# A change to a kernel

A Trainium2 kernel in raw Bass. Each change is traced through the code before it is run; then its result is given, and at the end why.

## The inputs

From the reference program:

~~~python
D_MODEL = 1024
BATCH = 1
SEQ = 256
DEPTH = 1
DEC_BATCH = 1
DEC_SEQ = 64
PAST_LEN = 512
CHUNK = 64
N_META = 16
N_HEADS = 8
N_KV = 2
Q_PER_KV = N_HEADS // N_KV
HEAD_DIM = 64
D_ATTN = N_HEADS * HEAD_DIM
D_KV = N_KV * HEAD_DIM
WINDOW = 128
WIN_CHUNKS = WINDOW // CHUNK
ROPE_DIM = HEAD_DIM // 4
ROPE_THETA = 500000.0
D_RNN = D_MODEL
N_RNN_BLOCKS = 8
RNN_BLOCK = D_RNN // N_RNN_BLOCKS
CONV_W = 4
LRU_C = 8.0
N_GROUPS = 4
EXPERTS_PER_GROUP = 4
N_EXPERTS = N_GROUPS * EXPERTS_PER_GROUP
TOP_K_INNER = 2
D_EXPERT = 512
ALPHA = (2 * DEPTH) ** 0.25
BETA = (8 * DEPTH) ** -0.25
LN_EPS = 1e-5
D_IN = D_ATTN + 2 * D_KV + 2 * D_RNN + 2 * D_MODEL
IN_SPLITS = (D_ATTN, D_ATTN + D_KV, D_ATTN + 2 * D_KV, D_ATTN + 2 * D_KV + D_RNN, D_ATTN + 2 * D_KV + 2 * D_RNN)
kernel_name = 'hybrid_swa_sink_rglru_hmoe_stream_step'
~~~

The reference program's inputs, by name, type and shape:

~~~text
x_prompt: float32 [1, 256, 1024]
x_sample: float32 [1, 64, 1024]
cache_meta_k: float32 [1, 1, 16, 2, 64]
cache_meta_v: float32 [1, 1, 16, 2, 64]
cache_win_k: float32 [1, 1, 128, 2, 64]
cache_win_v: float32 [1, 1, 128, 2, 64]
state_conv: float32 [1, 1, 3, 1024]
state_h: float32 [1, 1, 1024]
meta_tokens: float32 [16, 1024]
ln_in_g: float32 [1024]
ln_in_b: float32 [1024]
w_in: float32 [1, 1024, 4864]
b_gate: float32 [1, 2048]
attn_sinks: float32 [1, 8]
conv_w: float32 [1, 4, 1024]
conv_b: float32 [1, 1024]
w_rg_a: float32 [1, 8, 128, 128]
b_rg_a: float32 [1, 1024]
w_rg_x: float32 [1, 8, 128, 128]
b_rg_x: float32 [1, 1024]
lru_lambda: float32 [1, 1024]
w_branch_attn: float32 [1, 512, 1024]
w_branch_rnn: float32 [1, 1024, 1024]
w_out: float32 [1, 1024, 1024]
ln1_g: float32 [1, 1024]
ln1_b: float32 [1, 1024]
w_group: float32 [1, 1024, 4]
b_group: float32 [1, 4]
w_router: float32 [1, 1024, 4, 4]
b_router: float32 [1, 4, 4]
w_gate: float32 [1, 16, 1024, 512]
w_up: float32 [1, 16, 1024, 512]
w_down: float32 [1, 16, 512, 1024]
ln2_g: float32 [1, 1024]
ln2_b: float32 [1, 1024]
~~~

## The kernel

This version passes the check below. Parts that the changes do not touch are left out, as marked.

~~~python
from contextlib import ExitStack
import numpy as np
import concourse.bass as bass
from concourse import mybir
F32 = mybir.dt.float32
F32R = mybir.dt.float32r
I32 = mybir.dt.int32
ALU = mybir.AluOpType
ACT = mybir.ActivationFunctionType
AX_X = mybir.AxisListType.X
P = 128
D = 1024
KD = D // P
SEQ, DEC, META = 256, 64, 16
NTOK = SEQ + DEC
NALL = NTOK + META
CHUNK, WIN = 64, 128
NH, NKV, HD = 8, 2, 64
# ... lines 19 to 28 left out
NE = NG * EPG
FE = 512
KF = FE // P
# ... lines 32 to 35 left out
TW = TP + GAP + DEC
XPAD = TW + GAP
FIRST, REST = 64, 32
CAP = FIRST + REST
LEVELS = NTOK // CAP
NOV = 2 * NTOK // (CAP + 1)
NITEM = NE + NOV
# ... lines 43 to 46 left out
PIECE = KD * P
U_QKV, U_XR, U_GR, U_GATE, U_PROJ, U_OUT = 0, 3, 7, 11, 19, 27
NUNIT = 31
AHEAD = 4
# ... lines 51 to 59 left out
def const_layout():
    cols, at = {}, 0
# ... lines 62 to 64 left out
        cols[name] = (at, at + n)
# ... lines 66 to 104 left out
class Ring:
# ... lines 106 to 108 left out
    def bank(self, name):
# ... lines 110 to 126 left out
    def f_full(self, name):
        return self.sems(name)[0]
    def f_free(self, name):
        return self.sems(name)[1]
class Steps:
    def __init__(self, eng, sem):
        self.eng, self.sem, self.n = eng, sem, 0
    def __call__(self, inst):
        inst.then_inc(self.sem, 1)
# ... lines 136 to 186 left out
def build(nc, t, outs):
    (y_prompt, y_sample, meta_k, meta_v, win_k, win_v, conv_p, h_p, new_k, new_v, conv_s, h_s) = outs
    with ExitStack() as ctx:
        def sb(name, shape, dt=F32):
            return ctx.enter_context(nc.sbuf_tensor(name, shape, dt))
        def sem(name):
            return ctx.enter_context(nc.semaphore(name))
        EXP = KD * FE + KD * FE + KF * D
        HALF_Z = KD // 2 * (NALL + META)
        with ExitStack() as under:
            def lower(name, n, dt=F32R):
                return under.enter_context(nc.sbuf_tensor(name, [P, n], dt))
# ... lines 199 to 203 left out
            lower("under_rest", EXP - (RING + 2) * UNIT - HALF_Z + 3 * D, F32)
            z_high = lower("z_high", 2 * HALF_Z)
            rnn_low = lower("rnn_low", KD * NTOK)
            attn_low = lower("attn_low", 4 * NTOK)
            lower("under_merged", KD * NTOK + 160, F32)
# ... lines 209 to 216 stand in the diff
        work = sb("work", [P, NWORK])
        gb = sb("norm_rows", [P, 2, D])
        const = sb("const", [P, NCONST])
        small = sb("small", [P, 900])
# ... lines 221 to 225 left out
            def take(self, *dims):
                n = int(np.prod(dims))
                ap = self.t[:, self.at:self.at + n]
                self.at += n
                assert self.at <= self.end, (self.at, self.end)
                if len(dims) == 2:
                    ap = ap.rearrange("p (a b) -> p a b", b=dims[1])
                if len(dims) == 3:
                    ap = ap.rearrange("p (a b c) -> p a b c", b=dims[1], c=dims[2])
                return ap
        def cst(name):
            return const[:, CC[name][0]:CC[name][1]]
        ident, before, ones = cst("ident"), cst("before"), cst("ones")
# ... lines 239 to 264 left out
        high = [high_t[:, i * PIECE:(i + 1) * PIECE].rearrange("p (k n) -> p k n", n=P) for i in range(AHEAD)]
        low = [low_t[:, i * UNIT:(i + 1) * UNIT].rearrange("p (k n) -> p k n", n=2 * P) for i in range(RING)]
        raw = [ring[i].rearrange("p (k n) -> p k n", n=2 * P) for i in range(RING)]
        w_gate = [slots[:, i * EXP:i * EXP + KD * FE].rearrange("p (k f) -> p k f", f=FE) for i in range(3)]
        w_up = [slots[:, i * EXP + KD * FE:i * EXP + 2 * KD * FE].rearrange("p (k f) -> p k f", f=FE)
                for i in range(3)]
        w_down = [slots[:, i * EXP + 2 * KD * FE:(i + 1) * EXP].rearrange("p (k f) -> p k f", f=D)
                  for i in range(3)]
        area = Area(work, 0, NWORK)
        rows = area.take(3, D)
# ... lines 275 to 281 left out
        ea = Area(work, 3 * D, NWORK)
        ea.take(2 * 2 * 512 + 6 * NTOK)
        own = [own_t[:, 2 * i:2 * i + 2, :] for i in range(3)]
        slot_rows, same = ea.take(2, NTOK), ea.take(NTOK)
        w_table = ea.take(3, NITEM)
# ... lines 287 to 294 stand in the diff
        rnn_h = z_high[:, 0:KD * NTOK].rearrange("p (k n) -> p k n", n=NTOK)
        rnn_l = rnn_low[:, :].rearrange("p (k n) -> p k n", n=NTOK)
        attn_h = attn_high[:, :].rearrange("p (k n) -> p k n", n=NTOK)
        attn_l = attn_low[:, :].rearrange("p (k n) -> p k n", n=NTOK)
# ... lines 299 to 309 left out
        sp4, nsp4 = sm.take(KD), sm.take(KD)
        sp_t = [sm.take(KD) for _ in range(6)]
        mx, m_c, nm, es, rs, dn, rd = [sm.take(2, 4) for _ in range(7)]
        wr = sb("router", [P, KD, 20])
# ... lines 314 to 320 stand in the diff
        place, slot_f = sm.take(12), sm.take(6)
        exi, exo = rt.take(15), rt.take(15)
        g_top, tie_top = rt.take(3), rt.take(3)
        top = [rt.take(3) for _ in range(2)]
        g_hot, e_sel = rt.take(3, 4), rt.take(3, 4)
        hot = [rt.take(3, 4) for _ in range(2)]
        cross = rt.take(3, 4, 4)
        e_hot = [rt.take(3, NE) for _ in range(2)]
        rank, level, past = (rt.take(3, NE) for _ in range(3))
        spot = rt.take(2, 3 * NE).rearrange("p w (j e) -> p w j e", e=NE)
        e_pick = rt.take(2, 6 * NE).rearrange("p w (k j e) -> p w k j e", j=3, e=NE)
        count_e, ov, ov_end, base = (rt.take(NE) for _ in range(4))
        ov_cmp, ov_exp = rt.take(NOV, NE), rt.take(NOV)
# ... lines 334 to 336 left out
        banks = [ctx.enter_context(nc.psum_tensor(f"bank{i}", [P, 512], F32)) for i in range(8)]
        names_m, names_s = pe_fills()
        M = Ring(banks[0:4], [sem(f"m_full{i}") for i in range(4)], [sem(f"m_free{i}") for i in range(4)], names_m)
        S = Ring(banks[4:8], [sem(f"s_full{i}") for i in range(4)], [sem(f"s_free{i}") for i in range(4)], names_s)
        TB, HB, SUM, TH, YB, BB = banks[0:2], banks[2], banks[3:5], banks[5], banks[6], banks[7]
        REST_SUM = [SUM, SUM, [TH, BB]]
# ... lines 343 to 379 left out
        chosen = sem("chosen")
# ... lines 381 to 389 left out
        ha_full, ha_tanh, ha_half, ha_made = [sem(f"ha_{n}") for n in ("full", "tanh", "half", "made")]
        hta_full, hta_made = sem("hta_full"), sem("hta_made")
        ya_full, high_y, low_y = sem("ya_full"), sem("y_high_made"), sem("y_low_made")
        hb_full, hb_tanh, hb_half, hb_made = [sem(f"hb_{n}") for n in ("full", "tanh", "half", "made")]
        htb_full, htb_made = sem("htb_full"), sem("htb_made")
        yb_full, high_yb, low_yb = sem("yb_full"), sem("y_rest_high_made"), sem("y_rest_low_made")
        la_full, la_tanh, la_half, la_made = [sem(f"last_hidden_{n}") for n in ("full", "tanh", "half", "made")]
        lt_full, lt_made, ly_full = [sem(f"last_{n}") for n in ("turned", "turned_made", "down")]
        high_ly, low_ly = sem("last_high_made"), sem("last_low_made")
# ... lines 399 to 410 left out
        def rest_words(eng, i):
            return word(eng, i + W_REST, 1), word(eng, i + W_BEFORE, NE)
        LAST = NE - 1
# ... lines 414 to 430 left out
        def high_of(eng, n):
            u, ks, cols = piece_of(n)
# ... lines 433 to 437 left out
            nc.scalar.copy(high[n % AHEAD][:, ks, :], raw[u % RING][:, ks, cols]).then_inc(high_made, 1)
        def low_of(eng, n):
            u, ks, cols = piece_of(n)
# ... lines 441 to 450 left out
        def _(sp):
# ... lines 452 to 458 left out
            def unit(u):
# ... lines 460 to 469 left out
                elif u < U_OUT:
                    mp, kind = divmod(u - U_PROJ, 2)
                    cols = slice(256 * mp, 256 * mp + 256)
# ... lines 473 to 646 left out
        def _(pe):
            pe.wait_ge(const_in, 16)
            def transpose_rows(kind, j, n):
                for h in range(2):
                    b = S.claim(pe, (kind, j, h))
                    for k in range(4):
                        kk = 4 * h + k
                        mm = nc.tensor.transpose(b[:, k * P:k * P + n], rows[0:n, j, kk * P:kk * P + P], ident[0:n, 0:n])
                    mm.then_inc(S.f_full((kind, j, h)), 1)
            def parts(n):
                u, _, cols = piece_of(n)
# ... lines 658 to 669 left out
            for j, u in QKV_ORDER:
# ... lines 671 to 682 left out
                for k in range(KD):
# ... lines 684 to 686 left out
                    mm = nc.tensor.matmul(b[0:n, 0:256], zl[k // 4][:, k % 4, z], wh[:, k, :], start=False, stop=(k == KD - 1))
                mm.then_inc(M.f_full(("qkv", j, u)), 1)
            pe.wait_ge(vec_in, 128)
            b = S.claim(pe, "vec")
            nc.tensor.transpose(b[:, 0:NVEC], vrow[0:NVEC, :], ident[0:NVEC, 0:NVEC]).then_inc(S.f_full("vec"), 1)
            def chan_split(n, rhs):
# ... lines 693 to 696 left out
                for k in range(kk):
# ... lines 698 to 701 left out
                    mm = nc.tensor.matmul(o, wl[:, k, :], xh, start=False, stop=(k == kk - 1))
                mm.then_inc(M.f_full(chan_of(n)), 1)
# ... lines 704 to 708 left out
            for j in range(3):
                n = OUT_ROWS[j]
                b = M.claim(pe, ("QT", j))
                for c in range(4):
                    mm = nc.tensor.transpose(b[:, c * P:c * P + n], qkv[0:n, j, c * P:c * P + P], ident[0:n, 0:n])
                mm.then_inc(M.f_full(("QT", j)), 1)
            b = M.claim(pe, "KT")
            for j in range(3):
                n = TILE_ROWS[j]
                mm = nc.tensor.transpose(b[:, P * j:P * j + n], qkv[0:n, j, NH * HD:NH * HD + P], ident[0:n, 0:n])
            mm.then_inc(M.f_full("KT"), 1)
# ... lines 720 to 723 left out
            nc.tensor.transpose(b[:, P:P + DEC + META], kS[0:DEC + META, :], ident[0:DEC + META, 0:DEC + META])\
                .then_inc(M.f_full("KS"), 1)
            pe.wait_ge(rg_in, 32)
            for c in range(KD):
                pe.wait_ge(conv_made, c + 1)
                for w, kind in enumerate("ri"):
                    b = M.claim(pe, (kind, c))
                    nc.tensor.matmul(b[:, 0:TW], w_rg[:, w, c, :], xc[:, c, :], start=True, stop=True)\
                        .then_inc(M.f_full((kind, c)), 1)
            def scores(c):
                for half in range(2):
                    pair = (half, 2 + half)
                    into = [S.claim(pe, ("S", c, g)) for g in pair]
                    rows_of = [slice(HD * kv, HD * kv + HD) for kv in range(NKV)]
                    q = [qT[hp, c, P * half:P * half + P] for hp in rows_of]
                    if c < 4:
# ... lines 740 to 742 left out
                        for kv, hp in enumerate(rows_of):
                            nc.tensor.matmul(into[kv][:, hi - lo:hi - lo + META], q[kv], kT[hp, NTOK:NALL], start=True, stop=True)\
                                .then_inc(S.f_full(("S", c, pair[kv])), 1)
                    else:
                        for kv, hp in enumerate(rows_of):
                            nc.tensor.matmul(into[kv][:, 0:WIN + DEC + META], q[kv], kTs[hp, :], start=True, stop=True)\
                                .then_inc(S.f_full(("S", c, pair[kv])), 1)
            def turn_probs(c):
                blocks = chunk_blocks(c)
                pe.wait_ge(prob_ready, c + 1)
                for i, (at, n) in enumerate(blocks):
                    b = M.claim(pe, ("PT", c, i))
                    for g in range(4):
                        mm = nc.tensor.transpose(b[0:n, g * P:g * P + P], prob[c % 2][:, g, at:at + n], ident)
                    mm.then_inc(M.f_full(("PT", c, i)), 1)
            def attend(c):
# ... lines 759 to 764 left out
                for i, (at, n) in enumerate(blocks):
                    for kv in range(NKV):
# ... lines 767 to 772 left out
                        mm = nc.tensor.matmul(b[HD * kv:HD * kv + HD, 0:2 * P], v, pT[0:n, i, 2 * P * kv:2 * P * kv + 2 * P],
                                              start=(i == 0), stop=(i == len(blocks) - 1))
                mm.then_inc(M.f_full(("PV", c)), 1)
# ... lines 776 to 804 left out
            nc.tensor.transpose(b[0:64, 0:P], stage, ident).then_inc(S.f_full("tail"), 1)
            pe.wait_ge(merge_made, KD)
            def logits(j):
# ... lines 808 to 814 left out
                return nc.tensor.matmul(b[0:n, 20 * j:20 * j + 20], ones[0:1, 0:n], br[:, :], start=False, stop=True)
            for kind, j in OUT_ORDER:
# ... lines 817 to 826 left out
                for h in range(2):
                    b = S.claim(pe, ("out", j, h))
                    for q in range(2):
# ... lines 830 to 832 left out
                        for k in range(KD):
                            mm = nc.tensor.matmul(b[0:n, 256 * q:256 * q + 256], merged[:, k, P * j:P * j + n], w[:, k, :],
                                                  start=(k == 0), stop=(k == KD - 1))
                    mm.then_inc(S.f_full(("out", j, h)), 1)
# ... lines 837 to 849 stand in the diff
                for j in range(3):
                    mm = nc.tensor.matmul(b[0:CAP, 0:NITEM], rank_hot[:, k, CAP * j:CAP * j + CAP], item_hot[:, k, NITEM * j:NITEM * j + NITEM],
                                          start=(k == 0 and j == 0), stop=(k == 1 and j == 2))
            mm.then_inc(S.f_full("index"), 1)
            pe.wait_ge(route_done, 1)
            pe.wait_ge(spread, 1)
            for k, b in enumerate((YB, BB)):
                nc.tensor.matmul(b[:, 0:NTOK], ones, diag[:, 3 * k:3 * k + 3, :].rearrange("p j n -> p (j n)")[:, 0:NTOK], start=True, stop=True)\
                    .then_inc(slots_full, 1)
            def turn(i, s, n):
                pe.wait_ge(xg_in[s], 16 * (n + 1))
                wait_past(pe, xt_made, i)
                cols = xg[s][0:CAP, :].rearrange("c (p k) -> c k p", k=KD)
                for h in range(2):
                    for k in range(4):
                        mm = nc.tensor.transpose(TB[h][:, k * CAP:k * CAP + CAP], cols[:, 4 * h + k, :], ident[0:CAP, 0:CAP])
                mm.then_inc(xt_full, 1)
            def tiles(bank, cols, lhsT, rhs, kk, m):
                for k in range(kk):
                    for j in range(P // m):
                        mm = nc.tensor.matmul(bank[m * j:m * j + m, cols], lhsT(k), rhs(k, j), start=(k == 0), stop=(k == kk - 1))
# ... lines 871 to 880 stand in the diff
            def add(i, s, j):
                if j == 0:
                    pe.wait_ge(low_y, i + 1)
                    pe.wait_ge(own_made, i + 1)
                wait_past(pe, sum_free, 3 * i + j)
                add_tile(SUM, own_first(s), y_parts, j).then_inc(sum_full, 1)
            def hidden(item, s, n, full, between=None):
                pe.wait_ge(xt_made, item + 1)
                pe.wait_ge(g_in[s], 16 * (n + 1))
                tiles(HB, slice(0, 256), lambda k: xT[s][:, k, 0:FIRST],
                      lambda k, j: w_gate[s][:, k, 256 * j:256 * j + 256], KD, FIRST)
# ... lines 892 to 894 left out
                tiles(HB, slice(256, 512), lambda k: xT[s][:, k, 0:FIRST],
                      lambda k, j: w_up[s][:, k, 256 * j:256 * j + 256], KD, FIRST).then_inc(full, 1)
                if between is not None:
                    add(*between, 1)
            def down(i, s, n):
# ... lines 900 to 902 left out
                tiles(YB, slice(0, 512), lambda k: hT_a[:, P * (k % 2) + FIRST * (k // 2):P * (k % 2) + FIRST * (k // 2) + FIRST],
                      lambda k, j: w_down[s][:, k, 512 * j:512 * j + 512], KF, FIRST).then_inc(ya_full, 1)
            def turn_hidden(made, count, full):
                pe.wait_ge(made, count)
                for h in range(2):
                    mm = nc.tensor.transpose(TH[:, P * h:P * h + P], hid_a[:, P * h:P * h + P], ident)
                mm.then_inc(full, 1)
            def down_last():
                pe.wait_ge(lt_made, 1)
                for h in range(2):
                    pe.wait_ge(d_last[h], 16)
                    for k in (2 * h, 2 * h + 1):
                        for j in range(2):
                            x = hT_a[:, P * (k % 2) + FIRST * (k // 2):P * (k % 2) + FIRST * (k // 2) + FIRST]
                            mm = nc.tensor.matmul(YB[FIRST * j:FIRST * j + FIRST, :], x, w_down[0][:, k, 512 * j:512 * j + 512],
# ... lines 918 to 932 stand in the diff
                wait_past(pe, sum_free, summed)
                for j in range(3):
                    if j == 1:
# ... lines 936 to 943 stand in the diff
            def round_of(n, first):
                for s in range(3):
                    i = 3 * n + s
# ... lines 947 to 958 stand in the diff
            with pe.Fori(1, NE // 3) as n:
                round_of(n, False)
            for j in range(3):
# ... lines 962 to 966 left out
            with pe.If(count > 0):
                with pe.Fori(0, count) as v:
# ... lines 969 to 971 left out
                    turn_hidden(ha_made, v + NE, hta_full)
                    down(v + LAST, 1, v + NE // 3)
                    pe.wait_ge(low_y, v + NE)
                    for j in range(3):
                        pe.wait_ge(sum_free, 3 * (v + LAST) + j)
                        add_tile(SUM, own_first(1), y_parts, j).then_inc(sum_full, 1)
# ... lines 978 to 987 left out
            has, b = rest_words(pe, LAST)
# ... lines 989 to 995 left out
            for j in range(3):
                add_tile(SUM_LAST[j], own[0][:, 0, :], y_parts, j).then_inc(last_sum[j], 1)
        @block.scalar
        def _(act):
            step = Steps(act, act_step)
            run = nc.scalar.activation
            def norm_rows_load(g, b):
                for i, name in enumerate((g, b)):
                    row = t[name] if len(t[name].shape) == 2 else t[name].rearrange("(o d) -> o d", o=1)
                    act.dma_start(gb[:, i, :], row.to_broadcast([P, D])).then_inc(norm_in, 16)
            def deviation(i, j, n):
                act.wait_ge(var_ready, 3 * i + j + 1)
                run(rstd[0:n, j:j + 1], mv[0:n, j, 1:2], ACT.Sqrt, bias=eps[0:n, :], scale=1.0).then_inc(std_ready, 1)
# ... lines 1009 to 1011 left out
            for i in range(2):
                for h in range(2):
                    b = S.arrived(act, ("scale", i, h))
                    nc.scalar.copy(gb[:, i, 512 * h:512 * h + 512], b[:, :]).then_inc(S.f_free(("scale", i, h)), 1)
            def token_high(j):
                n = TILE_ROWS[j]
                at = META + P * j
                for h in range(2):
# ... lines 1020 to 1022 left out
                    nc.scalar.copy(zh[:, 4 * h:4 * h + 4, at:at + n], b[:, :, 0:n]).then_inc(zh_made, 1)
# ... lines 1024 to 1033 left out
            for j, u in QKV_ORDER:
# ... lines 1035 to 1041 left out
                nc.scalar.copy(dst, src).then_inc(M.f_free(("qkv", j, u)), 1)
# ... lines 1043 to 1046 left out
            run(sp_t[1], sp_t[0], ACT.Exp, scale=-1.0).then_inc(lam_exp, 1)
            for c in range(KD):
                b = M.arrived(act, ("xr", c))
                nc.scalar.copy(xpad[:, c, GAP:GAP + TP], b[:, 0:TP])
                nc.scalar.copy(xpad[:, c, TP + 2 * GAP:XPAD], b[:, TP:NALL]).then_inc(M.f_free(("xr", c)), 1)
# ... lines 1052 to 1059 left out
            nc.scalar.copy(kT, b[:, 0:NALL]).then_inc(M.f_free("KT"), 1)
            b = M.arrived(act, "KS")
            nc.scalar.copy(kTs, b[:, 0:WIN + DEC + META]).then_inc(M.f_free("KS"), 1)
# ... lines 1063 to 1073 left out
            def exps(c):
# ... lines 1075 to 1081 left out
                run(es[:, c % 2, :], m_c[:, c % 2, :], ACT.Exp).then_inc(exp_made, 1)
            def gelu_inner(h):
                act.wait_ge(gelu_cube, h + 1)
                run(gel, gel, ACT.Tanh, scale=(2.0 / np.pi) ** 0.5).then_inc(gelu_tanh, 1)
            def gelu_square(h):
# ... lines 1087 to 1089 left out
                run(gel, rnnT[:, 4 * h:4 * h + 4, :], ACT.Square, scale=0.044715 ** 0.5).then_inc(gelu_sq, 1)
            def take(f):
                kind, m = FILLERS[f]
                if (kind, m) == ("gl", 0):
                    act.wait_ge(rnn_made, 2)
                    act.wait_ge(tail_staged, 1)
                b = M.arrived(act, (kind, m))
                if kind == "gr":
                    nc.scalar.copy(rnnT[:, m, :], b[:, 0:NTOK]).then_inc(M.f_free((kind, m)), 1)
                else:
                    w = int(kind == "gl")
                    run((merged, gl_tanh)[w][:, m, :], b[:, 0:NTOK], ACT.Tanh, bias=hbg[:, KD * w + m:KD * w + m + 1], scale=0.5)\
                        .then_inc(M.f_free((kind, m)), 1)
# ... lines 1103 to 1106 left out
            def turned_probs(c):
                for i, (_, n) in enumerate(chunk_blocks(c)):
# ... lines 1109 to 1111 left out
                    nc.scalar.copy(pT[0:n, i, :], b[0:n, :]).then_inc(M.f_free(("PT", c, i)), 1)
            for c in range(CHUNKS):
# ... lines 1114 to 1116 left out
                if c == 0:
                    act.wait_ge(gate_prod, 4)
                    run(inp[:, :, :], inp[:, :, :], ACT.Sqrt, scale=0.25).then_inc(sqrt_made, 1)
# ... lines 1120 to 1134 left out
            nc.scalar.copy(attn_h, attnT).then_inc(attn_high_made, 1)
            take_and_round(last - 3, last)
            take(last)
            for h in range(2):
                four = slice(4 * h, 4 * h + 4)
                nc.scalar.copy(rnn_h[:, four, :], rnnT[:, four, :]).then_inc(rnn_high_made, 1)
# ... lines 1141 to 1145 left out
            def turned(j):
# ... lines 1147 to 1149 left out
                for h in range(2):
                    b = S.arrived(act, ("z1T", j, h)).rearrange("p (k n) -> p k n", n=P)
                    nc.scalar.copy(z1T[:, 4 * h:4 * h + 4, P * j:P * j + n], b[:, :, 0:n])\
# ... lines 1153 to 1160 left out
            run(exo, exi, ACT.Exp).then_inc(lg_exp, 1)
            for k, b in enumerate((YB, BB)):
                act.wait_ge(slots_full, k + 1)
                nc.scalar.copy(slot_rows[:, k, :], b[:, 0:NTOK]).then_inc(slots_made, 1)
# ... lines 1165 to 1179 stand in the diff
                    rest(b)
            act.wait_ge(route_done, 1)
            def round_of(n, first):
# ... lines 1183 to 1191 stand in the diff
            y_high(LAST - 1)
            act.wait_ge(xt_full, NE)
            for i, name in enumerate(("ln2_g", "ln2_b")):
                act.dma_start(gb[0:1, i, :], t[name]).then_inc(norm2_in, 16)
# ... lines 1196 to 1201 left out
            for i in range(2):
                for h in range(2):
                    act.wait_ge(norm2_full, 2 * i + h + 1)
                    nc.scalar.copy(gb[:, i, 512 * h:512 * h + 512], TB[h][:, :]).then_inc(norm2_made, 1)
            gate_tanh(la_full, 1, la_tanh)
            has, b = rest_words(act, LAST)
# ... lines 1208 to 1214 stand in the diff
        def _(dve):
            step = Steps(dve, dve_step)
            V = nc.vector
            tt, stt, ts = V.tensor_tensor, V.scalar_tensor_tensor, V.tensor_scalar
            def alone(inst):
                step(inst)
                step.settle()
# ... lines 1222 to 1226 left out
            def normed(i, j, n):
                if j == 0 and i == 0:
                    for w in range(2):
                        for h in range(2):
                            S.emptied(dve, ("scale", w, h))
# ... lines 1232 to 1236 left out
                step(stt(rows[0:n, j, :], rows[0:n, j, :], mv[0:n, j, 0:1], gb[0:n, 0, :], ALU.subtract, ALU.mult))
# ... lines 1238 to 1312 left out
            for c in range(0, KD, 2):
# ... lines 1314 to 1318 left out
                for j in range(1, CONVW):
                    for q in (c, c + 1):
                        dve.wait_ge(dve_step, step.n if j == CONVW - 1 and q > c else step.n - 1)
                        inst = stt(xc[:, q, :], xpad[:, q, j:j + TW], vc("conv_w", KD * j + q), xc[:, q, :], ALU.mult, ALU.add)
                        if j < CONVW - 1:
                            step(inst)
                        else:
                            inst.then_inc(conv_made, 1)
            for f in range(FILL[0]):
                low_of(dve, P_GR + f)
            for c in range(0, KD, 2):
# ... lines 1330 to 1334 left out
                stt(inp[:, two, :], asq[:, :, :], 1.0, inp[:, two, :], ALU.add, ALU.mult).then_inc(gate_prod, 1)
                dve.wait_ge(gate_prod, c // 2 + 1)
            def softmax_max(c):
# ... lines 1338 to 1348 left out
                tt(m_c[:, k, :], sink, m_c[:, k, :], ALU.subtract).then_inc(max_ready, 1)
            def softmax_norm(c):
# ... lines 1351 to 1357 left out
                for g in range(4):
                    inst = ts(prob[k][:, g, 0:n], prob[k][:, g, 0:n], rd[:, k, g:g + 1], None, ALU.mult)
                inst.then_inc(prob_ready, 1)
# ... lines 1361 to 1371 left out
            def gelu_cubes(h):
                dve.wait_ge(gelu_sq, h + 1)
                M.emptied(dve, ("gr", 4 * h + 3))
                stt(gel, gel, 1.0, rnnT[:, 4 * h:4 * h + 4, :], ALU.add, ALU.mult).then_inc(gelu_cube, 1)
            def branch(h):
                four = slice(4 * h, 4 * h + 4)
                dve.wait_ge(gelu_tanh, h + 1)
                stt(rnnT[:, four, :], gel, 1.0, rnnT[:, four, :], ALU.add, ALU.mult).then_inc(gelu_done, 1)
# ... lines 1380 to 1416 left out
            tt(attn_l, attnT, attn_h, ALU.subtract).then_inc(attn_low_made, 1)
            for n in range(P_PROJ, P_PROJ + AHEAD - 1):
                low_of(dve, n)
            for h in range(2):
                four = slice(4 * h, 4 * h + 4)
                dve.wait_ge(rnn_high_made, h + 1)
                tt(rnn_l[:, four, :], rnnT[:, four, :], rnn_h[:, four, :], ALU.subtract).then_inc(rnn_low_made, 1)
            low_of(dve, P_PROJ + AHEAD - 1)
            for q, (kind, m) in enumerate(PROJS):
# ... lines 1426 to 1428 left out
                inst = stt(gate[:, m, :], gate[:, m, :], 1.0, b[:, 0:NTOK], ALU.add, ALU.mult)
                inst.then_inc(M.f_free((kind, m)), 1)
# ... lines 1431 to 1439 left out
            for j in range(3):
                n = OUT_ROWS[j]
                for h in range(2):
                    half = rows[0:n, j, 512 * h:512 * h + 512]
                    b = S.arrived(dve, ("out", j, h))
                    stt(half, b[0:n, :], 0.5, half, ALU.mult, ALU.add).then_inc(S.f_free(("out", j, h)), 1)
# ... lines 1446 to 1465 left out
            step(tt(exi3, glog, bc(g_top.unsqueeze(2), 3, 4), ALU.subtract))
# ... lines 1467 to 1473 left out
            alone(stt(e_sel, hot[0], -1e30, e_sel, ALU.mult, ALU.add))
            first_max(e_sel, top[1], hot[1])
            tt(exi[:, 12:15], top[1], top[0], ALU.subtract).then_inc(lg_exp_in, 1)
            for k in range(2):
                for j in range(3):
                    step(tt(e_hot[k][:, j].rearrange("p (g e) -> p g e", e=EPG), bc(g_hot[:, j, :].unsqueeze(2), 4, 4),
                            bc(hot[k][:, j, :].unsqueeze(1), 4, 4), ALU.mult))
# ... lines 1481 to 1486 stand in the diff
            step.settle()
            alone(tt(g_top, g_top, tie_top, ALU.mult))
            alone(V.reciprocal(weight[0], g_top))
            alone(tt(weight[1], weight[0], exo[:, 12:15], ALU.mult))
            b = S.arrived(dve, "ranks")
            step(V.tensor_copy(rank, b[:, 0:3 * NE].rearrange("p (j e) -> p j e", e=NE)))
            V.tensor_copy(count_e, b[:, 3 * NE:4 * NE]).then_inc(S.f_free("ranks"), 1)
            step.settle()
            S.emptied(dve, "ranks")
            for m in range(1, LEVELS + 1):
                if m == 1:
                    step(ts(ov, count_e, float(CAP), None, ALU.is_gt))
                    step(ts(level, rank, float(CAP), None, ALU.is_ge))
                else:
                    step(stt(ov, count_e, float(CAP * m), ov, ALU.is_gt, ALU.add))
                    step(stt(level, rank, float(CAP * m), level, ALU.is_ge, ALU.add))
                step.settle()
            step(V.tensor_tensor_scan(ov_end, ones[:, 0:NE], ov, 0.0, ALU.mult, ALU.add))
            step(ts(past, level, 1.0, None, ALU.min))
            step(stt(spot[:, 1], level, -float(CAP), rank, ALU.mult, ALU.add))
            step.settle()
            alone(stt(base, ov_end, float(NE - 1), ov, ALU.add, ALU.subtract))
# ... lines 1509 to 1524 left out
            for k in range(2):
                inst = tt(ih[:, 3 * k:3 * k + 3], ih[:, 3 * k:3 * k + 3], bc(cst("token").unsqueeze(2), 3, NITEM), ALU.mult)
                if k == 0:
                    step(inst)
            inst.then_inc(selected, 1)
# ... lines 1530 to 1538 left out
            tt(ctrl_i[:, W_BEFORE:W_TOTAL], ov_end, ov, ALU.subtract).then_inc(ctrl_done, 1)
            dve.wait_ge(ctrl_done, 1)
            b = S.arrived(dve, "index")
            V.tensor_copy(index_i[0:CAP, :], b[0:CAP, 0:NITEM]).then_inc(route_done, 1)
            dve.wait_ge(route_done, 1)
            tt(diag, bc(ident.unsqueeze(1), 6, P), bc(slot_f.unsqueeze(2), 6, P), ALU.mult).then_inc(spread, 1)
# ... lines 1545 to 1550 left out
            def columns(i, s):
                dve.wait_ge(xt_full, i + 1)
                for h in range(2):
                    cp = V.tensor_copy(xT[s][:, 4 * h:4 * h + 4, :], TB[h][:, 0:4 * CAP].rearrange("p (k c) -> p k c", c=CAP))
                cp.then_inc(xt_made, 1)
            def silu(n, th, out, gate, up, tanh, half, made):
                dve.wait_ge(tanh, n)
                stt(th, th, 1.0, gate, ALU.add, ALU.mult).then_inc(half, 1)
                dve.wait_ge(half, n)
                stt(out, th, 0.5, up, ALU.mult, ALU.mult).then_inc(made, 1)
# ... lines 1561 to 1568 stand in the diff
                for h in range(2):
                    half = rows[0:n, j, 512 * h:512 * h + 512]
                    inst = stt(half, into[h][0:n, :], w_own[s][0:n, j:j + 1], half, ALU.mult, ALU.add)
                    if done is None:
                        step(inst)
                if done is not None:
                    inst.then_inc(done, 1)
            def hidden_columns(n):
# ... lines 1577 to 1585 stand in the diff
            def maybe_rest(i, s):
# ... lines 1587 to 1593 stand in the diff
                add_sum(SUM, sum_full, 3 * i + j + 1, s, j, sum_free)
            def round_of(n, first):
                for s in range(3):
                    i = 3 * n + s
                    adds = not first or s == 2
                    if adds:
                        add_first(i - 2, (s + 1) % 3, 0)
                    silu_first(i + 1)
# ... lines 1602 to 1612 stand in the diff
            for j in range(3):
                add_first(LAST - 2, (LAST - 2) % 3, j)
            low_part(y_parts, YB, high_y, LAST, low_y)
            for j in range(3):
                add_first(LAST - 1, (LAST - 1) % 3, j)
            count, total = overflow_words(dve)
            with dve.If(count > 0):
                with dve.Fori(0, count) as v:
# ... lines 1621 to 1623 left out
                    hidden_columns(v + NE)
                    low_part(y_parts, YB, high_y, v + NE, low_y)
                    for j in range(3):
                        add_sum(SUM, sum_full, 3 * (v + LAST) + j + 1, 1, j, sum_free)
            silu(1, th_a, hid_a, HB[:, 0:256], HB[:, 256:512], la_tanh, la_half, la_made)
            has, b = rest_words(dve, LAST)
            with dve.If(has > 0):
                rest(b + count, 0)
            dve.wait_ge(lt_full, 1)
            V.tensor_copy(hT_a, TH[:, 0:256]).then_inc(lt_made, 1)
            low_part(y_parts, YB, high_ly, 1, low_ly)
# ... lines 1635 to 1662 left out
~~~

## The check

Each version is built for the chip and then run in the instruction-level simulator with its race detector on. The run must end, and the outputs must be finite and agree with the reference within bounds. A version can fail by a data race, a semaphore race, a deadlock, NaN or inf, wrong values, a read of memory that it has not written, or a refusal by the build. The simulator fills memory that was never written with NaN and refuses most reads of bytes that still belong to an earlier tile.

## Change 1, to the kernel above

~~~diff
--- before.py
+++ after.py
@@ -209,8 +209,8 @@
             attn_high = lower("attn_high", 4 * NTOK)
         with ExitStack() as under:
             under.enter_context(nc.sbuf_tensor("under_rows", [P, 3 * EXP + 3 * D], F32))
-            y_parts = under.enter_context(nc.sbuf_tensor("y_parts", [P, 2, 512], F32R))
-            yr_parts = under.enter_context(nc.sbuf_tensor("y_rest_parts", [P, 2, 512], F32R))
+            y_parts = under.enter_context(nc.sbuf_tensor("y_parts", [P, D], F32R))
+            yr_parts = under.enter_context(nc.sbuf_tensor("y_rest_parts", [P, D], F32R))
             own_t = under.enter_context(nc.sbuf_tensor("own_tokens", [P, 6, NTOK], F32R))
         slots = sb("expert_slots", [P, 3 * EXP])
         NWORK = 3 * D + KD * (NALL + META) + 2 * KD * NTOK + 4 * NTOK + 160
@@ -287,8 +287,8 @@
         w_own = [ea.take(3) for _ in range(3)]
         xT = [ea.take(KD, CAP) for _ in range(3)]
         xg = [gb[:, 0, :], ea.take(D), gb[:, 1, :]]
-        th_a, hT_a, th_b, hT_b = ea.take(256), ea.take(256), ea.take(P), ea.take(KF, FIRST)
-        hid_a, hid_b = th_a, th_b
+        th_a, hT_a, hid_b, hT_b = ea.take(256), ea.take(256), ea.take(256), ea.take(256)
+        hid_a = th_a
         diag = work[:, 3 * D:3 * D + 6 * P].rearrange("p (c n) -> p c n", n=P)
         in_item = work[:, 3 * D + 6 * P:3 * D + 6 * P + 6 * NITEM].rearrange("p (c i) -> p c i", i=NITEM)
         gl_tanh = slots[:, 2 * EXP - KF * D:2 * EXP - KF * D + KD * NTOK].rearrange("p (k n) -> p k n", n=NTOK)
@@ -314,7 +314,7 @@
         br = sb("router_bias", [1, 20])
         rt = Area(work, 3 * D + KD * (NALL + META) + KD * NTOK + 4 * NTOK, NWORK)
         logit = rt.take(3, 20)
-        e_sum = rt.take(3, NE)
+        e_sum, e_upto = rt.take(3, NE), rt.take(3, NE)
         rank_hot = rt.take(2, 3 * CAP)
         item_hot = rt.take(2, 3 * NITEM)
         weight = [sm.take(3) for _ in range(2)]
@@ -837,13 +837,11 @@
             logits(2).then_inc(S.f_full("logits"), 1)
             pe.wait_ge(chosen, 1)
             b = S.claim(pe, "ranks")
-            for j in range(3):
-                for i in range(j):
-                    nc.tensor.matmul(b[:, NE * j:NE * j + NE], ones, e_sum[:, i, :], start=(i == 0), stop=False)
-                nc.tensor.matmul(b[:, NE * j:NE * j + NE], before, e_sum[:, j, :], start=(j == 0), stop=True)
-            for i in range(3):
-                mm = nc.tensor.matmul(b[:, NE * 3:NE * 4], ones, e_sum[:, i, :], start=(i == 0), stop=(i == 2))
-            mm.then_inc(S.f_full("ranks"), 1)
+            chosen_flat = e_sum.rearrange("p j e -> p (j e)")
+            nc.tensor.matmul(b[:, 0:3 * NE], before, chosen_flat, start=True, stop=False)
+            pe.wait_ge(chosen, 2)
+            nc.tensor.matmul(b[:, NE:3 * NE], ones, e_upto[:, 0:2].rearrange("p j e -> p (j e)"), start=False, stop=True)
+            nc.tensor.matmul(b[:, 3 * NE:4 * NE], ones, e_upto[:, 2, :], start=True, stop=True).then_inc(S.f_full("ranks"), 1)
             pe.wait_ge(selected, 1)
             b = S.claim(pe, "index")
             for k in range(2):
@@ -871,10 +869,8 @@
                 return mm
             def add_tile(into, own_s, parts, j):
                 n = min(P, own_s.shape[-1] - P * j)
-                for w in range(2):
-                    for h in range(2):
-                        half = slice(FIRST * h, FIRST * h + FIRST)
-                        mm = nc.tensor.matmul(into[h][0:n, :], own_s[half, P * j:P * j + n], parts[half, w, :], start=(w == 0), stop=(w == 1))
+                for h in range(2):
+                    mm = nc.tensor.matmul(into[h][0:n, :], own_s[:, P * j:P * j + n], parts[:, 512 * h:512 * h + 512], start=True, stop=True)
                 return mm
             def own_first(s):
                 return own[s].rearrange("p h n -> p (h n)")[:, 0:3 * P]
@@ -918,15 +914,20 @@
                                                   start=(k == 0), stop=(k == KF - 1))
                 mm.then_inc(ly_full, 1)
             def rest(i, s, n, b, summed, last=False):
-                tiles(BB, slice(0, P), lambda k: xT[s][:, k, FIRST:CAP], lambda k, j: w_gate[s][:, k, P * j:P * j + P], KD, REST)
-                tiles(BB, slice(P, 2 * P), lambda k: xT[s][:, k, FIRST:CAP], lambda k, j: w_up[s][:, k, P * j:P * j + P], KD, REST)\
-                    .then_inc(hb_full, 1)
-                pe.wait_ge(hb_made, b + 1)
-                nc.tensor.transpose(BB[:, 2 * P:3 * P], hid_b, ident).then_inc(htb_full, 1)
+                for w, cols in ((w_gate, slice(0, 256)), (w_up, slice(256, 512))):
+                    for k in range(KD):
+                        for j in range(2):
+                            mm = nc.tensor.matmul(BB[FIRST * j:FIRST * j + REST, cols], xT[s][:, k, FIRST:CAP], w[s][:, k, 256 * j:256 * j + 256],
+                                                  start=(k == 0), stop=(k == KD - 1))
+                mm.then_inc(hb_full, 1)
+                pe.wait_ge(hb_made, 2 * b + 2)
+                for h in range(2):
+                    mm = nc.tensor.transpose(TH[:, P * h:P * h + P], hid_b[:, P * h:P * h + P], ident)
+                mm.then_inc(htb_full, 1)
                 for done, count in [(d, 16) for d in d_last] if last else [(d_in[s], 16 * (n + 1))]:
                     pe.wait_ge(done, count)
                 pe.wait_ge(htb_made, b + 1)
-                tiles(BB, slice(0, 512), lambda k: hT_b[:, k, :],
+                tiles(BB, slice(0, 512), lambda k: hT_b[:, P * (k % 2) + FIRST * (k // 2):P * (k % 2) + FIRST * (k // 2) + FIRST],
                       lambda k, j: w_down[s][:, k, 512 * j:512 * j + 512], KF, FIRST).then_inc(yb_full, 1)
                 pe.wait_ge(low_yb, b + 1)
                 pe.wait_ge(own_made, i + 1)
@@ -936,8 +937,8 @@
                         pe.wait_ge(rest_sum_free, 3 * b + 1)
                     add_tile(REST_SUM[j], own[s][:, 1, :], yr_parts, j).then_inc(rest_sum_full, 1)
                 pe.wait_ge(rest_sum_free, 3 * b + 3)
-            def maybe_rest(i, s, n, summed):
-                has, b = rest_words(pe, i)
+            def maybe_rest(i, s, n, summed, words):
+                has, b = words
                 with pe.If(has > 0):
                     rest(i, s, n, b, summed)
             pe.wait_ge(ctrl_done, 1)
@@ -947,12 +948,13 @@
                     adds = not first or s == 2
                     hidden(i, s, n, ha_full, (i - 2, (s + 1) % 3) if adds else None)
                     turn(i + 1, (s + 1) % 3, n + (s + 1) // 3)
+                    words = rest_words(pe, i)
                     if not (first and s == 0):
                         down(i - 1, (s - 1) % 3, n if s else n - 1)
+                    maybe_rest(i, s, n, 3 * (i - 2) + 2 if adds else 0, words)
+                    turn_hidden(ha_made, i + 1, hta_full)
                     if adds:
                         add(i - 2, (s + 1) % 3, 2)
-                    maybe_rest(i, s, n, 3 * (i - 1) if adds else 0)
-                    turn_hidden(ha_made, i + 1, hta_full)
             turn(0, 0, 0)
             pe.wait_ge(slots_made, 2)
             round_of(0, True)
@@ -1165,15 +1167,21 @@
             def gate_tanh(full, count, done):
                 act.wait_ge(full, count)
                 run(th_a, HB[:, 0:256], ACT.Tanh, scale=0.5).then_inc(done, 1)
+            def high_part(parts, bank, made):
+                for h in range(2):
+                    half = slice(FIRST * h, FIRST * h + FIRST)
+                    nc.scalar.copy(parts[half, 512 * h:512 * h + 512], bank[half, :]).then_inc(made, 1)
             def y_high(i):
                 act.wait_ge(ya_full, i + 1)
                 wait_past(act, sum_full, 3 * i)
-                nc.scalar.copy(y_parts[:, 0, :], YB[:, :]).then_inc(high_y, 1)
+                high_part(y_parts, YB, high_y)
             def rest(b):
                 act.wait_ge(hb_full, b + 1)
-                run(th_b, BB[:, 0:P], ACT.Tanh, scale=0.5).then_inc(hb_tanh, 1)
+                for j in range(2):
+                    quarter = slice(FIRST * j, FIRST * j + REST)
+                    run(hid_b[quarter, :], BB[quarter, 0:256], ACT.Tanh, scale=0.5).then_inc(hb_tanh, 1)
                 act.wait_ge(yb_full, b + 1)
-                nc.scalar.copy(yr_parts[:, 0, :], BB[:, :]).then_inc(high_yb, 1)
+                high_part(yr_parts, BB, high_yb)
             def maybe_rest(i):
                 has, b = rest_words(act, i)
                 with act.If(has > 0):
@@ -1183,9 +1191,9 @@
                 for s in range(3):
                     i = 3 * n + s
                     gate_tanh(ha_full, i + 1, ha_tanh)
+                    maybe_rest(i)
                     if not (first and s == 0):
                         y_high(i - 1)
-                    maybe_rest(i)
             round_of(0, True)
             with act.Fori(1, NE // 3) as n:
                 round_of(n, False)
@@ -1208,7 +1216,7 @@
             with act.If(has > 0):
                 rest(b + count)
             act.wait_ge(ly_full, 1)
-            nc.scalar.copy(y_parts[:, 0, :], YB[:, :]).then_inc(high_ly, 1)
+            high_part(y_parts, YB, high_ly)
             for j in range(3):
                 deviation(2, j, OUT_ROWS[j])
         @block.vector
@@ -1481,6 +1489,10 @@
             step.settle()
             alone(tt(e_sum, e_hot[0], e_hot[1], ALU.add))
             tt(e_sum, e_sum, bc(cst("valid").unsqueeze(2), 3, NE), ALU.mult).then_inc(chosen, 1)
+            dve.wait_ge(chosen, 1)
+            step(V.tensor_copy(e_upto[:, 0], e_sum[:, 0]))
+            alone(tt(e_upto[:, 1], e_sum[:, 0], e_sum[:, 1], ALU.add))
+            tt(e_upto[:, 2], e_upto[:, 1], e_sum[:, 2], ALU.add).then_inc(chosen, 1)
             dve.wait_ge(lg_exp, 1)
             step(V.tensor_reduce(g_top, exo[:, 0:12].rearrange("p (j g) -> p j g", g=NG), AX_X, ALU.add))
             step(ts(tie_top, exo[:, 12:15], 1.0, None, ALU.add))
@@ -1561,8 +1573,12 @@
             def silu_first(n):
                 silu(n, th_a, hid_a, HB[:, 0:256], HB[:, 256:512], ha_tanh, ha_half, ha_made)
             def low_part(parts, bank, high, n, made):
-                dve.wait_ge(high, n)
-                stt(parts[:, 1, :], bank[:, :], 1.0, parts[:, 0, :], ALU.mult, ALU.subtract).then_inc(made, 1)
+                for h in range(2):
+                    half, other = slice(FIRST * h, FIRST * h + FIRST), slice(FIRST * (1 - h), FIRST * (1 - h) + FIRST)
+                    cols = slice(512 * h, 512 * h + 512)
+                    dve.wait_ge(high, 2 * n - 1 + h)
+                    inst = stt(parts[other, cols], bank[half, :], 1.0, parts[half, cols], ALU.mult, ALU.subtract)
+                inst.then_inc(made, 1)
             def add_sum(into, full, count, s, j, done=None):
                 n = OUT_ROWS[j]
                 dve.wait_ge(full, count)
@@ -1577,9 +1593,11 @@
                 dve.wait_ge(hta_full, n)
                 V.tensor_copy(hT_a, TH[:, 0:256]).then_inc(hta_made, 1)
             def rest(b, s):
-                silu(b + 1, th_b, hid_b, BB[:, 0:P], BB[:, P:2 * P], hb_tanh, hb_half, hb_made)
+                for j in range(2):
+                    quarter = slice(FIRST * j, FIRST * j + REST)
+                    silu(2 * b + 1 + j, hid_b[quarter, :], hid_b[quarter, :], BB[quarter, 0:256], BB[quarter, 256:512], hb_tanh, hb_half, hb_made)
                 dve.wait_ge(htb_full, b + 1)
-                V.tensor_copy(hT_b[:, :, 0:REST], BB[:, 2 * P:3 * P].rearrange("p (k c) -> p k c", c=REST)).then_inc(htb_made, 1)
+                V.tensor_copy(hT_b, TH[:, 0:256]).then_inc(htb_made, 1)
                 low_part(yr_parts, BB, high_yb, b + 1, low_yb)
                 for j in range(3):
                     add_sum(REST_SUM[j], rest_sum_full, 3 * b + j + 1, s, j, rest_sum_free)
@@ -1587,7 +1605,7 @@
                 has, b = rest_words(dve, i)
                 with dve.If(has > 0):
                     rest(b, s)
-            V.memset(hT_b[:, :, REST:FIRST], 0.0)
+            V.memset(hid_b, 0.0)
             columns(0, 0)
             dve.wait_ge(rows_scaled2, 3)
             def add_first(i, s, j):
@@ -1602,11 +1620,12 @@
                     columns(i + 1, (s + 1) % 3)
                     if adds:
                         add_first(i - 2, (s + 1) % 3, 1)
+                    maybe_rest(i, s)
+                    hidden_columns(i + 1)
+                    if adds:
                         add_first(i - 2, (s + 1) % 3, 2)
                     if not (first and s == 0):
                         low_part(y_parts, YB, high_y, i, low_y)
-                    maybe_rest(i, s)
-                    hidden_columns(i + 1)
             round_of(0, True)
             with dve.Fori(1, NE // 3) as n:
                 round_of(n, False)
~~~

### Trace

1. Hunks in order.
 - `y_parts`, `yr_parts`: [P,2,512] to [P,D], same bytes.
 - `ea`: th_b (128) goes, `hid_b` is 256, `hT_b` stays 256.
 - `rt`: `e_upto` adds 48 words.
 - PE ranks: three matmuls, `chosen` reaches 2.
 - `add_tile`: one K=128 matmul per half.
 - PE `rest`: BB outputs at partitions 0 and 64 (32 rows, N=256), transposes into TH, `hb_made` 2b+2.
 - PE round: words read early, rest and turn_hidden before `add(...,2)`, `summed` changed.
 - ACT: `high_part` (two increments), quarter tanh, rest before y_high.
 - DVE: `e_upto`, split `low_part` and silu, full copy to `hT_b`, memset of `hid_b`, reordered round.

2. Does `ea` still fit? NOV = 640//97 = 6, so NITEM = 22. Takes: 3968, 640, 320, 66, 9, 2304, 1024, then 4·256 = 1024. The sum is 9355. NWORK − 3D = 8·352 + 5120 + 1280 + 160 = 9376. The assertion `self.at <= self.end` holds with 21 words left.

3. Does `rt` fit, and does its shift matter? It starts at 3D+6656 and has 2720 words. Printed takes come to 60+48+48+576+132+30+6+6+24+24+48+96+144+96+192+64+102 = 1696, ending at 8352. `th_a` starts at 8331, so the tail of `ov_cmp` and `ov_exp` now lies under it. The first write of th_a is ACT's gate tanh, after `act.wait_ge(route_done, 1)`; the routing arithmetic precedes that on DVE. `hid_b` at 8843 is memset after `spread`. Lines 334 to 336 are left out.

4. Ranks. `before` over all three tiles fills columns 0:48 with start. Then `ones` times `e_upto[:,0:2]` adds e0 to tile 1 and e0+e1 to tile 2 in 16:48, where the bits are set. Counts use e0+e1+e2 in 48:64; that start clears the bank's bits only, as the Trainium skill's PSUM page says, and nothing accumulates afterwards. Columns 0:16 get no stop=True of their own; the same page gives last_mm no effect on hardware. The numbers equal the old nested sums.

5. Are `e_upto` reads ordered? DVE waits `chosen` 1 before reading e_sum, `alone` settles the first two slices, the last add increments `chosen` to 2, and PE waits 2 before either `ones` matmul. That increment waits for nothing from PE's ranks, so no cycle.

6. Parts layout. YB half h holds columns 512h. ACT writes high to `parts[half, cols]`, DVE writes low to `parts[other, cols]`. For h=0: high in rows 0:64, low in 64:128, columns 0:512. For h=1: high in 64:128, low in 0:64, columns 512:1024. All 128x1024 is written. The old code used `own_s[half]` of either half with the same token map, so K=128 gives high plus low. For the rest item, `own[s][:,1,:]` rows 32:64 and 96:128 were already operands before.

7. Counts on `high_y`: item i adds 2; DVE calls with n=i+1 and waits 2i+1 and 2i+2. Item 0: 1, 2. Item 7: 15, 16. Item 14: 29, 30. `high_ly` is waited at 1 and 2, after `high_part` gives 2. `made` rises once, after h=1, so consumers' values stand. The DVE stt has one PSUM and one SBUF input, both starting at the same partition; only its output starts elsewhere.

8. Bank conflict in YB? After the first increment DVE reads YB 0:64 while ACT may read YB 64:128. These are different quadrants, which the Trainium skill's PSUM page states may be accessed at once. DVE reads 64:128 only after ACT's second increment. In `rest`, DVE takes 0:32 while ACT takes 64:96: quadrants 0 and 2, likewise apart.

9. Write after read on y_parts: ACT waits sum_full 3i before item i. With `add(i-2,2)` moved, does PE reach it? y_high(i-1) needs sum_full 3(i-1), given by that add at the end of PE round i. Had ACT kept y_high before its rest, PE would have waited inside rest for it; ACT now runs `maybe_rest(i)` first. DVE likewise runs rest, hidden_columns, add_first 2, then low_part. No cycle.

10. Orders by hand, i=0: PE hidden, turn(1), rest(0) with summed 0, turn_hidden. ACT tanh, rest. DVE silu, columns, rest, hidden_columns. These match. i=2: PE has issued sums 1 and 2 of item 0; rest needs sum_free 3·0+2 = 2. DVE frees j=0 and j=1 before its rest. i=7: summed 17, sum_free 17 after j=1 of item 5. Afterwards PE waits rest_sum_free 3b+3 before reusing SUM for j=2.

11. down(i-1) runs before rest; it needs the columns and y release of round i-1, both in DVE round i-1. The waits at 900 to 902 are left out. hT_a is overwritten only after hta_full i+1, which follows down(i-1) on PE, where matmuls complete in order.

12. Rest arithmetic. Partition 64j+c of BB holds hidden 256j..+255. The transpose of block h puts hidden 256j+128h+f at column 128h+64j+c. With k=2j+h the slice starts at P*(k%2)+FIRST*(k//2), which matches. Rows 32:64 and 96:128 of hid_b are zero from `V.memset(hid_b, 0.0)` and no writer touches them, so each 64-wide slice is finite.

13. Could ACT's tanh meet the memset? DVE issues the memset before `columns(0, 0)`. PE waits xt_made before hidden and hence before hb_full, and ACT waits hb_full. `columns`, whose last copy increments `xt_made`, is later in that queue than the memset, and the memset is not read by its neighbour. Ordered.

14. Counts in rest: hb_tanh, hb_half and hb_made rise 2 per b; silu waits 2b+1 and 2b+2, PE waits 2b+2. The next tanh on hid_b waits hb_full, after PE's transposes. In-place silu has its `half` wait.

15. TH users: DVE's copy of hta for item i-1 precedes its rest(i), and the PE side rests on down's unseen hta_made wait. Inside rest, REST_SUM[2] writes TH after htb_made; turn_hidden writes it after rest_sum_free 3b+3. BB is overwritten by down after hb_made 2b+2, and by sum 2 after low_yb.

16. Slot release: SP and GpSimd lines are left out. Rest(i) reads weights and own[s] before hta_full i+1, as before, and now even before the sum of i-2 completes, so such a signal covers more. PE needs own of item i, whose slot was last summed in round i-1.

17. Weighing: no printed line gives a fault. The riskiest new access is the rest transpose into TH; it is closed by rest_sum_free 3b+3 and htb_made on the printed side and by down's hidden wait for the earlier columns. Residual risk lies in the quadrant-level sharing of YB and BB and in the left-out waits. The forecast is a pass.

Verdict before the run: it passes the check (chance of passing: 77 in 100).

### Result

The version passed the check.

## Why change 1 passed

A near version deadlocked:

~~~text
DeadlockException: Deadlock detected!
simulate(): machine quiescent with 20 timeline(s) still parked — deadlock:
  core 0 I-3350: parked on SemWait { wait: SyncWait { sync_type: semaphore, id: 200, ant_name: Some("hb_made"), wait_mode: sem_ge_reg, wait_value: None, wait_reg: Some("PE_tmp_3347") }, receive_overhead_ns: 29 }
  core 0 I-4617: parked on SemWait { wait: SyncWait { sync_type: semaphore, id: 224, ant_name: Some("sum_full"), wait_mode: sem_ge_reg, wait_value: None, wait_reg: Some("Activation_tmp_4614") }, receive_overhead_ns: 8 }
[cut]
~~~

From that version to this one:

~~~diff
--- before.py
+++ after.py
@@ -1192,7 +1192,7 @@
                     i = 3 * n + s
                     gate_tanh(ha_full, i + 1, ha_tanh)
+                    maybe_rest(i)
                     if not (first and s == 0):
                         y_high(i - 1)
-                    maybe_rest(i)
             round_of(0, True)
             with act.Fori(1, NE // 3) as n:
~~~

The easiest break is the ACT queue. PE now issues `add(i - 2, (s + 1) % 3, 2)` after `maybe_rest(i, s, n, ...)`. `y_high(i - 1)` does `wait_past(act, sum_full, 3 * i)` with its own argument, so it needs 3(i-1), the value that this last add of item i-2 gives. For i = 2 the target is 3, and only two sums of item 0 precede PE's rest.

The line that keeps it right is `maybe_rest(i)` placed before `y_high(i - 1)` in ACT's round. In the near version it stood after, which closes a cycle when an item has a rest: PE in `rest` waits `hb_made`; DVE's silu there waits `hb_tanh`; the tanh stands in ACT's rest, behind `y_high`; that waits `sum_full`, which PE has yet to give.

The message shows two of these waits: I-3350 with register `PE_tmp_3347` on `hb_made`, and I-4617 with register `Activation_tmp_4614` on `sum_full`. The DVE link is cut from the printed part, so it is likely and read from the code. The deciding rule comes from the code: each queue's waits block what follows, so ACT must meet rest and sum in PE's order.

The trace in hindsight. The forecast was right. Step 9 decided it: it names `sum_full` 3(i-1), the add moved behind PE's rest, and the hang if `y_high` stayed first on ACT, which is the near version's message. Step 10 matches the three queues, with recounted values 2 and 17 for `summed`. Step 17 ranks the transpose into TH as riskiest, though the near run shows the ACT order to be it. None of them is false. Steps 3, 11, 15 and 16 rest partly on left-out lines. The pass settles for the checker the work-area overlap in step 3, the quadrant sharing in step 8 and the TH reuse in step 15; on the chip these are not run.

To carry over. When a change moves a producer's signal behind a conditional block on one engine, check in every other queue that serves that block that no wait on the moved signal stands ahead of its part of the block.
